# A change to a kernel

A Trainium2 kernel in raw Bass. Each change is traced through the code before it is run; then its result is given, and at the end why.

## The inputs

From the reference program:

~~~python
D_MODEL = 1024
BATCH = 1
SEQ = 256
DEPTH = 2
HEAD_DIM = 64
D_MIX = D_MODEL
A_WIDTH = D_MIX // 4
A_GROUPS = A_WIDTH // HEAD_DIM
CHUNK = 128
B_WIDTH = D_MIX // 2
B_HEADS = B_WIDTH // HEAD_DIM
DILATED_PATTERNS = ((128, 1), (512, 4), (2048, 16))
C_WIDTH = D_MIX - A_WIDTH - B_WIDTH
C_HEADS = C_WIDTH // HEAD_DIM
RET_CHUNK = 128
ROPE_BASE = 10000.0
IN_COLS = 2 * A_WIDTH + 3 * B_WIDTH + 4 * C_WIDTH
N_GROUPS = 4
EXPERTS_PER_GROUP = 4
N_EXPERTS = N_GROUPS * EXPERTS_PER_GROUP
TOP_K_INNER = 2
EXPERT_HIDDEN = D_MODEL // 2
EPS = 1e-6
kernel_name = 'hybrid_gmlp_dilated_retention_hmoe'
_drawn_inputs = setup_inputs
def setup_inputs(seed: int = 0) -> dict:
    key = jax.random.key(seed)
    ks = jax.random.split(key, 20)
    L, D = DEPTH, D_MODEL
    def nrm(k, shape, scale):
        return scale * jax.random.normal(k, shape, jnp.float32)
    return {
        'x': nrm(ks[0], (BATCH, SEQ, D), 1.0),
        'norm1': 1.0 + nrm(ks[1], (L, D), 0.05),
        'w_in': nrm(ks[2], (L, D, IN_COLS), D ** -0.5),
        'a_ln_g': 1.0 + nrm(ks[3], (L, A_WIDTH), 0.05),
        'a_ln_b': nrm(ks[4], (L, A_WIDTH), 0.02),
        'a_ws': nrm(ks[5], (L, A_GROUPS, CHUNK, CHUNK), CHUNK ** -0.5),
        'a_bs': 1.0 + nrm(ks[6], (L, A_GROUPS, CHUNK), 0.1),
        'ret_gn': 1.0 + nrm(ks[7], (L, C_WIDTH), 0.05),
        'w_out': nrm(ks[8], (L, D_MIX, D), D_MIX ** -0.5),
        'norm2': 1.0 + nrm(ks[9], (L, D), 0.05),
        'router_g': nrm(ks[10], (L, D, N_GROUPS), D ** -0.5),
        'router_gb': nrm(ks[11], (L, N_GROUPS), 0.01),
        'router_e': nrm(ks[12], (L, D, N_EXPERTS), D ** -0.5),
        'router_eb': nrm(ks[13], (L, N_EXPERTS), 0.01),
        'w_gate': nrm(ks[14], (L, N_EXPERTS, D, EXPERT_HIDDEN), D ** -0.5),
        'w_up': nrm(ks[15], (L, N_EXPERTS, D, EXPERT_HIDDEN), D ** -0.5),
        'w_down': nrm(ks[16], (L, N_EXPERTS, EXPERT_HIDDEN, D), EXPERT_HIDDEN ** -0.5),
        'final_norm': 1.0 + nrm(ks[17], (D,), 0.05),
    }
def setup_inputs(seed=0):
    import zlib
    import numpy as np
    out = dict(_drawn_inputs(seed))
    spreads = {}
    factors = {'a_ln_b': 4.402, 'router_gb': 2.902}
    for name, (base, spread) in spreads.items():
        noise = np.random.default_rng([zlib.crc32(name.encode()), seed]).standard_normal(out[name].shape)
        drawn = base * np.exp(spread * noise) if base else spread * noise
        out[name] = jnp.asarray(drawn.astype(out[name].dtype))
    for name, factor in factors.items():
        out[name] = (out[name] * factor).astype(out[name].dtype)
    return out
~~~

## The kernel

This version passes the check below. Parts that the changes do not touch are left out, as marked.

~~~python
import numpy as np
import concourse.bass as bass
from concourse import mybir
from contextlib import ExitStack
F32 = mybir.dt.float32
F32R = mybir.dt.float32r
I32 = mybir.dt.int32
ALU = mybir.AluOpType
ACT = mybir.ActivationFunctionType
AX = mybir.AxisListType
P = 128
D = 1024
SEQ = 256
DEPTH = 2
T = SEQ // P
DC = D // P
HD = 64
COLS = 512
HID = D // 2
HC = HID // P
A_W, B_W, C_W = D // 4, D // 2, D // 4
# ... lines 22 to 25 left out
GROUP = 4
GROUP_SLOTS = GROUP * P
ROUTE = GROUPS + EXPERTS
# ... lines 29 to 34 stand in the diff
for _name, _w in CONST_PARTS:
    CONST_AT[_name] = (_n, _n + _w)
    _n += _w
CONST_COLS = _n
CONST_FIRST = 2 * P
def constant_table():
    c = np.zeros((P, CONST_COLS), np.float32)
# ... lines 42 to 44 left out
    i = np.arange(P)
    put("ident", np.eye(P))
    def logc(t, s):
        d = t[:, None] - s[None, :]
        n = ((d >= 0) & (d <= 128)) * 1.0 + ((d >= 0) & (d % 4 == 0)) + ((d >= 0) & (d % 16 == 0))
        return np.where(n > 0, np.log(np.maximum(n, 1)), NEG)
    put("logc", np.concatenate([logc(i, i), logc(i + P, np.arange(SEQ))], 1))
    g = 1.0 - 2.0 ** (-5.0 - np.arange(4))
    dist = np.concatenate([i[None, :] - i[:, None], P + i[None, :] - i[:, None]], 1)
    put("decay", np.where(dist[:, None, :] >= 0, g[None, :, None] ** np.maximum(dist, 0)[:, None, :], 0) * HD ** -0.5)
    half = HD // 2
    inv = np.float32(10000.0) ** (-np.arange(half, dtype=np.float32) / np.float32(half))
    ang = (np.arange(SEQ, dtype=np.float32)[None, :] * inv.astype(np.float32)[i % half, None]).astype(np.float32)
    put("cos", np.cos(ang.astype(np.float64)))
    put("sin", np.sin(ang.astype(np.float64)))
    sw = np.zeros((P, P))
    for m in range(P):
        if m % HD < half:
# ... lines 63 to 72 left out
class Signal:
    def __init__(self, sem, turn, start=0):
        self.sem, self.turn, self.start = sem, turn, start
    def at(self, i, k):
        return i * self.turn + (k + self.start)
# ... lines 78 to 81 left out
def hybrid_trunk(nc, x_in, norm1, w_in, a_ln_g, a_ln_b, a_ws, a_bs, ret_gn, w_out, norm2, router_g, router_gb,
                 router_e, router_eb, w_gate, w_up, w_down, final_norm, table, out):
    ctx = ExitStack()
    with ctx:
        ctx.enter_context(nc.allow_non_contiguous_dma("small parameters"))
        def sb(name, shape, dt=F32):
            return ctx.enter_context(nc.sbuf_tensor(name, shape, dt))
        def signal(name, turn, start=0):
            return Signal(ctx.enter_context(nc.semaphore(name)), turn, start)
        def settle(eng):
            eng.sem_inc(settled.sem)
# ... lines 93 to 99 left out
        piece_hi = [over("piece_hi0", [P, DC, COLS], gate_a_at + 4 * 2 * DC * SEQ)]
# ... lines 101 to 103 left out
        piece_lo = [over(f"piece_lo{s}", [P, DC, COLS], down_at + 4 * s * DC * COLS) for s in range(2)]
        piece = [down_w[:, s].rearrange("p c n -> p (c n)").rearrange("p (c n) -> p c n", c=DC) for s in range(2)]
# ... lines 106 to 113 left out
        za = sb("za", [P, T, 2 * A_W])
        vgc = sb("vgc", [P, T, 2 * C_W])
        x_lo = over("x_lo", [P, T, DC, P], nc.sbuf_base - 4 * T * D)
        at = 0
# ... lines 118 to 121 left out
        qkb = shared(8 * SEQ).rearrange("p (c t) -> p c t", c=8)
        vb = shared(T * B_W).rearrange("p (t n) -> p t n", t=T)
        qkc = shared(4 * SEQ).rearrange("p (c t) -> p c t", c=4)
        rot = shared(4 * SEQ).rearrange("p (c t) -> p c t", c=4)
        probsT = shared(2 * 12 * P).rearrange("p (k b j t) -> p k b j t", k=2, b=3, j=4)
        scores = sb("scores", [P, 4, 3 * P])
        y_lo = over("y_lo", [P, D], nc.sbuf_base - 4 * D)
        work0 = sb("work0", [P, D])
        work1 = sb("work1", [P, D])
        y_hi = over("y_hi", [P, D], nc.sbuf_base - 4 * D)
        work2 = sb("work2", [P, C_W * T])
        pickT = over("pickT", [P, 2, T, P], nc.sbuf_base - 4 * C_W * T)
        ws = sb("ws", [P, 4, P])
        sgate = sb("sgate", [P, T, C_W])
        wsT = sb("wsT", [P, 4, P])
        pick = over("pick", [P, T, 2 * GROUP, SLOTS], nc.sbuf_base - 4 * T * GROUP_SLOTS)
        ln_g = sb("ln_g", [P, A_W])
        ln_b = sb("ln_b", [P, A_W])
        gn_g = sb("gn_g", [P, C_W])
# ... lines 141 to 143 left out
        rw = sb("rw", [P, DC, ROUTE])
        rb = sb("rb", [P, ROUTE])
        sumsq = sb("sumsq", [P, T])
# ... lines 147 to 153 stand in the diff
        nmax = sb("nmax", [P, 2, 8])
        denom = sb("denom", [P, 2, 8])
        rdenom = sb("rdenom", [P, 2, 8])
        gsum = sb("gsum", [P, 8])
        r = {n: sb("r_" + n, [P, T, w]) for n, w in
             [("logit", ROUTE), ("gmax", 1), ("gsh", 4), ("gexp", 4), ("gsum", 1), ("gw", 1), ("geq", 4), ("gp", 1),
              ("goh", 4), ("gpen", 4), ("sel", EXPERTS), ("m1", 1), ("eq1", EXPERTS), ("p1", 1), ("oh1", EXPERTS),
              ("sel2", EXPERTS), ("m2", 1), ("eq2", EXPERTS), ("p2", 1), ("oh2", EXPERTS), ("d", 1), ("e", 1),
              ("e1", 1), ("w1", 1), ("w2", 1), ("t1", EXPERTS), ("assign", EXPERTS), ("cw", EXPERTS),
# ... lines 163 to 167 left out
        items = sb("items", [P, 2], I32)
# ... lines 169 to 171 left out
        spread = work2[:, 0:SEQ]
        rstd_row = work2[:, SEQ:2 * SEQ]
        he, sig = work0[:, 0:HID], work0[:, HID:2 * HID]
        heT = scores.rearrange("p j s -> p (j s)")[:, 0:HID].rearrange("p (c s) -> p c s", c=HC)
        psum = ctx.enter_context(nc.psum_tensor("psum", [P, 8, 512], F32))
        def C(name):
            a, b = CONST_AT[name]
            return const[:, a:b]
        x_loaded, ident_loaded, const_loaded = [signal(n, 16) for n in ("x_loaded", "ident_loaded", "const_loaded")]
        gain1_loaded, ws_loaded = signal("gain1_loaded", 16), signal("ws_loaded", 16)
        mix_params_loaded, route_params_loaded = signal("mix_params_loaded", 16 * 4), signal("route_params_loaded", 16 * 5)
# ... lines 183 to 185 left out
        x_mixed = signal("x_mixed", T)
        squared, summed = signal("squared", 1 + T), signal("summed", 1)
        spread_ready, rstd_spread = signal("spread_ready", 1), signal("rstd_spread", 1)
# ... lines 189 to 196 stand in the diff
        probs_turned = signal("probs_turned", 2)
# ... lines 198 to 209 stand in the diff
        x_hi_ready, x_lo_ready = signal("x_hi_ready", T), signal("x_lo_ready", T)
        routed, route_args, route_exps = signal("routed", 1), signal("route_args", 1), signal("route_exps", 1)
        assigned, ranked, items_ready = signal("assigned", 1), signal("ranked", 2), signal("items_ready", 1)
# ... lines 213 to 221 left out
        gated, upped, gate_tanh = signal("gated", 2, 8), signal("upped", 2, 8), signal("gate_tanh", 1)
        gate_open = signal("gate_open", 1)
        he_ready, he_turned, heT_ready = signal("he_ready", 1), signal("he_turned", 1), signal("heT_ready", 1)
# ... lines 225 to 233 stand in the diff
        w_in_p = w_in.rearrange("l (p c) n -> l p c n", c=DC)
        w_out_p = w_out.rearrange("l (p c) n -> l p c n", c=DC)
        gate_d = w_gate.rearrange("l (q e) (p c) n -> (l q) p e c n", e=2, c=DC)
        up_d = w_up.rearrange("l (q e) (p c) n -> (l q) p e c n", e=2, c=DC)
        down_d = w_down.rearrange("l (q e) (p c) n -> (l q) p e c n", e=2, c=HC)
        BQ, BK, ZA, CQK, CVG, BV = range(6)
        PIECE_BANK = (0, 2, 0, 2, 0, 0)
        PIECE_AFTER = {ZA: BQ + 1, CQK: BK + 1, CVG: ZA + 1, BV: CVG + 1}
        PIECE_COL = {BQ: 2 * A_W, BK: 2 * A_W + B_W, CQK: 2 * A_W + 3 * B_W, ZA: 0, BV: 2 * A_W + 2 * B_W,
                     CVG: 2 * A_W + 3 * B_W + 2 * C_W}
        SPLIT = {ZA: 0, CVG: 1, BV: 2, 6: 3, 7: 4}
        HI_BUFFER = {ZA: 0, CVG: 0, BV: 1, 6: 0, 7: 1}
        HI_AFTER = {CVG: ZA + 1, BV: CQK + 1, 6: CVG + 1, 7: BV + 1}
        def part_of(k):
            t, b = k // 2, k % 2
            return slice(None), slice(4 * b, 4 * b + 4), slice(t * P, (t + 1) * P)
        block = ctx.enter_context(nc.Block())
        @block.sync
        def _(sp):
            sp.dma_start(x[:], x_in.rearrange("b (t p) d -> p (b t) d", p=P)).then_inc(x_loaded.sem, 16)
            sp.wait_ge(range_zeroed.sem, 1)
            for l in range(DEPTH):
                first = 0 if l == 0 else sp.value_load(items[0:1, 1:2], min_val=0, max_val=4 * PAIRS * DEPTH)
                def load_piece(j, src):
# ... lines 258 to 260 left out
                    else:
                        sp.wait_ge(projected.sem, projected.at(l, j - 1))
                    settle(sp)
                    sp.dma_start(piece[s], src).then_inc(piece_loaded[s].sem, 16)
                def load_halves(dst, src, loaded, used, g, q, back=0, halves=(0, 1), experts=(0, 1)):
                    for b in halves:
                        if used is not None:
                            sp.wait_ge(used.sem, used.at(g, b + 1 - back * used.turn))
# ... lines 269 to 273 left out
                        if dst is down_w:
                            part = slice(2 * b, 2 * b + 2), slice(None)
                        else:
                            part = slice(4 * b, 4 * b + 4), slice(None)
# ... lines 278 to 326 left out
        def _(pool):
            def load_mix_params(l):
# ... lines 329 to 331 left out
                for dst, src in [
                        (bs[:], a_bs[bass.ds(l, 1)].rearrange("l g t -> (l t) g")),
                        (ln_g[:], row(a_ln_g).to_broadcast([P, A_W])),
                        (ln_b[:], row(a_ln_b).to_broadcast([P, A_W])),
                        (gn_g[:], row(ret_gn).to_broadcast([P, C_W]))]:
# ... lines 337 to 347 stand in the diff
                        (gain2[:], norm2[bass.ds(l, 1)].rearrange("l (p c) -> (l p) c", c=DC)),
                        (rw[:, :, 0:GROUPS], router_g[bass.ds(l, 1)].rearrange("l (p c) n -> (l p) c n", c=DC)),
                        (rw[:, :, GROUPS:ROUTE], router_e[bass.ds(l, 1)].rearrange("l (p c) n -> (l p) c n", c=DC)),
                        (rb[:, 0:GROUPS], row(router_gb).to_broadcast([P, GROUPS])),
                        (rb[:, GROUPS:ROUTE], row(router_eb).to_broadcast([P, EXPERTS]))]:
# ... lines 353 to 385 stand in the diff
                load_mix_params(l + 1)
            pool.wait_ge(decayed.sem, decayed.at(DEPTH - 1, 1))
            pool.dma_start(C("decay"), final_norm.rearrange("(a n) -> a n", a=1).to_broadcast([P, D])).then_inc(final_loaded.sem, 16)
            pool.wait_ge(final_loaded.sem, 16)
            pool.wait_ge(summed.sem, DEPTH + 1)
            pool.tensor_tensor(work1[:], x[:, 0, :], C("decay"), ALU.mult).then_inc(gained.sem, 1)
        @block.scalar
        def _(act):
            act.dma_start(const[:, 0:CONST_FIRST], table[:, 0:CONST_FIRST]).then_inc(ident_loaded.sem, 16)
            def square(t, dst):
                act.activation(dst[:], x[:, t, :], ACT.Square, accum_out=sumsq[:, t:t + 1]).then_inc(squared.sem, 1)
            act.wait_ge(x_loaded.sem, 16)
            square(0, work0)
            act.wait_ge(piece_loaded[0].sem, 16)
            act.dma_start(const[:, CONST_FIRST:], table[:, CONST_FIRST:]).then_inc(const_loaded.sem, 16)
            for l in range(DEPTH):
                first = 0 if l == 0 else act.value_load(items[0:1, 1:2], min_val=0, max_val=4 * PAIRS * DEPTH)
                def copy_turned(bank, count):
                    t, b = bank // 2, bank % 2
                    act.wait_ge(turned.sem, turned.at(l, count))
                    act.activation(hT[:, 4 * b:4 * b + 4, t * P:(t + 1) * P], psum[:, 4 + bank, :].rearrange("p (c t) -> p c t", c=4),
                                   ACT.Copy).then_inc(turn_copied_a.sem, 1)
                def split_hi(j):
                    act.wait_ge(piece_loaded[j % 2].sem, piece_loaded[j % 2].at(l, 16 * (j // 2 + 1)))
                    if j in HI_AFTER:
                        act.wait_ge(projected.sem, projected.at(l, HI_AFTER[j]))
                    for b in range(2):
                        act.activation(piece_hi[HI_BUFFER[j]][:, 4 * b:4 * b + 4, :], piece[j % 2][:, 4 * b:4 * b + 4, :],
                                       ACT.Copy).then_inc(piece_hi_ready.sem, 1)
                def copy_piece(j, dst):
                    act.wait_ge(projected.sem, projected.at(l, j + 1))
                    act.activation(dst, psum[:, PIECE_BANK[j], :], ACT.Copy).then_inc(proj_copied_a.sem, 1)
                def exps(k):
                    act.wait_ge(masked.sem, masked.at(l, k + 1))
                    for j in range(4):
                        act.activation(scores[:, j, 0:P], scores[:, j, 0:P], ACT.Exp, bias=nmax[:, k, j:j + 1],
                                       accum_out=denom[:, k, j:j + 1])
                        ins = act.activation(scores[:, j, P:3 * P], scores[:, j, P:3 * P], ACT.Exp,
                                             bias=nmax[:, k, 4 + j:5 + j], accum_out=denom[:, k, 4 + j:5 + j])
                    ins.then_inc(exped.sem, 1)
                def copy_probs(k):
                    act.wait_ge(probs_turned.sem, probs_turned.at(l, k + 1))
                    for b in (0, 2):
                        ins = act.activation(probsT[:, k, b].rearrange("p j t -> p (j t)"), psum[:, 4 + b, :], ACT.Copy)
                    ins.then_inc(probs_copied_a.sem, 1)
                act.wait_ge(turn_copied_d.sem, turn_copied_d.at(l, DC))
                act.activation(hT_parts[0][:], hT[:], ACT.Copy).then_inc(hT_hi_ready.sem, 1)
                copy_piece(BQ, qkb[:, 0:2, :].rearrange("p c t -> p (c t)"))
                split_hi(ZA)
# ... lines 435 to 452 stand in the diff
                for k in range(4):
                    act.wait_ge(turned.sem, turned.at(l, 5 + k))
                    act.activation(hT_parts[0][part_of(k)], psum[:, 4 + k, :].rearrange("p (c t) -> p c t", c=4),
                                   ACT.Copy).then_inc(hT_hi_ready.sem, 1)
                split_hi(7)
                for t in range(T):
                    act.wait_ge(x_mixed.sem, x_mixed.at(l, t + 1))
                    square(t, (work0, work1)[t])
                    copy_turned(2 * t, 9 + 2 * t)
                    copy_turned(2 * t + 1, 10 + 2 * t)
                    act.activation(x_hi[:, t], x[:, t, :].rearrange("p (q c) -> p c q", c=DC), ACT.Copy).then_inc(x_hi_ready.sem, 1)
                act.wait_ge(route_args.sem, route_args.at(l, 1))
                act.activation(r["gexp"][:], r["gsh"][:], ACT.Exp)
                act.activation(r["e"][:], r["d"][:], ACT.Exp).then_inc(route_exps.sem, 1)
                last = act.alloc_register(f"act_last{l}")
                def copy_pick(g0, i):
                    act.wait_ge(pick_turned.sem, pick_turned.item(g0, i, 1))
                    act.activation(slot_scales[:, i % 2, :], psum[:, 5, 0:2], ACT.Copy)
                    act.activation(pickT[:, i % 2].rearrange("p t n -> p (t n)"), psum[:, 4, 0:SEQ], ACT.Copy).then_inc(pickT_ready.sem, 1)
                def copy_tokens(g0, q):
                    for c in range(DC):
                        act.wait_ge(gathered.sem, gathered.group(g0, q, c + 1))
                        act.activation(xT[:, c, :], psum[:, 4 + c % 2, :], ACT.Copy, scale=gain2[:, c:c + 1]).then_inc(xT_ready.sem, 1)
                def item(g0, i):
                    act.wait_ge(pickT_ready.sem, pickT_ready.item(g0, i, 1))
                    act.wait_ge(gated.sem, gated.item(g0, i, 2))
                    act.activation(sig, psum[:, 0, :], ACT.Tanh, scale=slot_scales[:, i % 2, 0:1]).then_inc(gate_tanh.sem, 1)
                    act.wait_ge(he_turned.sem, he_turned.item(g0, i, 1))
                    act.activation(heT.rearrange("p c n -> p (c n)"), psum[:, 0, :], ACT.Copy).then_inc(heT_ready.sem, 1)
# ... lines 482 to 485 left out
                    for n, summed_up in ((0, y_summed.item(g0, i, 1)), (1, downed.item(g0, i, 2))):
                        act.wait_ge((y_summed, downed)[n].sem, summed_up)
                        act.activation(y_hi[:, n * COLS:(n + 1) * COLS], psum[:, 2 + n, :], ACT.Copy).then_inc(y_hi_ready.sem, 1)
# ... lines 489 to 499 left out
                square(0, work0)
            act.wait_ge(gained.sem, 1)
            act.wait_ge(last_rstd.sem, 1)
            act.activation(h[:, 0, :], work1[:], ACT.Copy, scale=rstd[:, 0:1]).then_inc(out_ready[0].sem, 1)
        @block.tensor
        def _(pe):
# ... lines 506 to 508 left out
            ident = C("ident")
# ... lines 510 to 512 left out
            for l in range(DEPTH):
                prev = 0 if l == 0 else pe.value_load(items[0:1, 1:2], min_val=0, max_val=4 * PAIRS * DEPTH)
                def turn(src, t):
# ... lines 516 to 523 left out
                    pe.wait_ge(piece_loaded[j % 2].sem, piece_loaded[j % 2].at(l, 16 * (j // 2 + 1)))
                def three_products(j, o, t, wait=False):
                    w = piece_hi[HI_BUFFER[j]], piece_lo[j % 2]
# ... lines 527 to 536 stand in the diff
                    return ins
                def project(j, between=None):
                    w, bank = piece[j % 2], PIECE_BANK[j]
                    piece_arrived(j)
                    if j in PIECE_AFTER:
                        pe.wait_ge(proj_copied_a.sem, proj_copied_a.at(l, PIECE_AFTER[j]))
                        pe.wait_ge(proj_copied_d.sem, proj_copied_d.at(l, PIECE_AFTER[j]))
                    if j in (BQ, BK, CQK):
                        for m in range(4):
                            o = psum[:, bank + m // 2, (m % 2) * SEQ:(m % 2 + 1) * SEQ]
# ... lines 547 to 550 left out
                            if m == 3:
                                ins.then_inc(projected.sem, 1)
                    else:
# ... lines 554 to 558 left out
                        ins.then_inc(projected.sem, 1)
                def score(k):
                    pe.wait_ge(proj_copied_a.sem, proj_copied_a.at(l, BK + 1))
                    pe.wait_ge(proj_copied_d.sem, proj_copied_d.at(l, BK + 1))
# ... lines 563 to 601 left out
                pe.matmul(psum[:, 3, 0:SEQ], C("ones"), spread, start=True, stop=True).then_inc(rstd_spread.sem, 1)
                project(BQ)
                pe.wait_ge(const_loaded.sem, 16)
# ... lines 605 to 614 left out
                pe.wait_ge(proj_copied_a.sem, proj_copied_a.at(l, CQK + 1))
                pe.wait_ge(proj_copied_d.sem, proj_copied_d.at(l, CQK + 1))
# ... lines 617 to 636 left out
                pe.wait_ge(vn_ready.sem, vn_ready.at(l, 1))
# ... lines 638 to 642 left out
                pe.wait_ge(proj_copied_a.sem, proj_copied_a.at(l, BV + 2))
# ... lines 644 to 666 left out
                pe.matmul(psum[:, 1, 16:32], C("ones"), asg[:, 0, :], start=False, stop=True).then_inc(ranked.sem, 1)
                pe.matmul(psum[:, 2, 0:EXPERTS], C("ones"), asg[:, 0, :], start=True, stop=False)
                pe.matmul(psum[:, 2, 0:EXPERTS], C("ones"), asg[:, 1, :], start=False, stop=True).then_inc(ranked.sem, 1)
# ... lines 670 to 702 left out
                def item(g0, i):
                    o = i % 2
                    halves = (g0 >> 1) + i // 2
                    for bank, w, loaded, turn_of, done in ((0, gate_w[o], gate_loaded[o], halves, gated), (1, up_w, up_loaded, g0 + i, upped)):
                        for c in range(DC):
                            if bank == 0 and i % GROUP == 0:
                                pe.wait_ge(xT_ready.sem, xT_ready.group(g0, i // GROUP, c + 1))
                            if c % 4 == 0:
                                pe.wait_ge(loaded[c // 4].sem, loaded[c // 4].at(turn_of, loaded[0].turn))
# ... lines 712 to 757 left out
                    scatter(g0, PAIRS - 1)
        @block.vector
# ... lines 760 to 767 stand in the diff
                    link(V.tensor_tensor(newton[:, 0:m], newton[:, 0:m], y0, ALU.mult))
                    ins = V.scalar_tensor_tensor(rstd[:, 0:m], newton[:, 0:m], 1.5, y0, ALU.add, ALU.mult)
# ... lines 770 to 780 left out
            def square():
                V.tensor_tensor_reduce(out=h[:, 1, :], in0=x[:, 1, :], in1=x[:, 1, :], scale=1.0, scalar=0.0,
                                       op0=ALU.mult, op1=ALU.add, accum_out=sumsq[:, 1:2]).then_inc(summed.sem, 1)
# ... lines 784 to 787 left out
            for l in range(DEPTH):
                step = [0]
                def link(ins):
                    step[0] += 1
                    ins.then_inc(v_step.sem, 1)
                    dve.wait_ge(v_step.sem, v_step.at(l, step[0]))
                def split_lo(j, b):
                    part = slice(None), slice(4 * b, 4 * b + 4)
                    dve.wait_ge(piece_hi_ready.sem, piece_hi_ready.at(l, 2 * SPLIT[j] + b + 1))
                    V.tensor_tensor(piece_lo[j % 2][part], piece[j % 2][part], piece_hi[HI_BUFFER[j]][part].bitcast(F32),
                                    ALU.subtract).then_inc(piece_split.sem, 1)
                def copy_piece(j, dst):
                    dve.wait_ge(projected.sem, projected.at(l, j + 1))
                    V.tensor_copy(dst, psum[:, PIECE_BANK[j] + 1, :]).then_inc(proj_copied_d.sem, 1)
# ... lines 802 to 824 left out
                def pick_group(g0, q):
                    cols = slice(2 * GROUP * q, 2 * GROUP * (q + 1))
                    dve.wait_ge(pick_turned.sem, pick_turned.item(g0, GROUP * q, 0))
                    for t in range(T):
                        V.tensor_tensor(pick[:, t], C("slot").unsqueeze(1).to_broadcast([P, 2 * GROUP, SLOTS]),
                                        r["rank"][:, t, cols].unsqueeze(2).to_broadcast([P, 2 * GROUP, SLOTS]), ALU.is_equal).then_inc(picked.sem, 1)
                def cut_ranks(g0, q):
                    rk = r["rank"][:, :, 2 * GROUP * q:2 * GROUP * (q + 1)]
                    dve.wait_ge(picked.sem, picked.group(g0, q + l, T))
                    V.tensor_scalar(rk, rk, -float(SLOTS), None, ALU.add).then_inc(ranks_cut.sem, 1)
# ... lines 835 to 837 left out
                link(V.tensor_scalar(meansq[:, 0:T], sumsq[:], 1.0 / D, EPS, ALU.mult, ALU.add))
                link(inverse_roots(T, link))
                V.tensor_tensor(spread.rearrange("p (t q) -> p t q", t=T), C("ident").unsqueeze(1).to_broadcast([P, T, P]),
                                rstd[:, 0:T].unsqueeze(2).to_broadcast([P, T, P]), ALU.mult).then_inc(spread_ready.sem, 1)
# ... lines 842 to 844 left out
                link(V.tensor_copy(rstd_row, psum[:, 3, 0:SEQ]))
# ... lines 846 to 852 left out
                dve.wait_ge(const_loaded.sem, 16)
                dve.wait_ge(hT_hi_ready.sem, hT_hi_ready.at(l, 1))
                V.tensor_tensor(hT_parts[1][:], hT[:], hT_parts[0][:].bitcast(F32), ALU.subtract).then_inc(hT_split.sem, 1)
                copy_piece(BQ, qkb[:, 2:4, :].rearrange("p c t -> p (c t)"))
                dve.wait_ge(ws_turned.sem, ws_turned.at(l, 1))
                V.tensor_tensor(wsT[:], psum[:, 7, :].rearrange("p (g t) -> p g t", g=4),
                                C("causal").unsqueeze(1).to_broadcast([P, 4, P]), ALU.mult).then_inc(ws_masked.sem, 1)
                split_lo(ZA, 0)
                copy_piece(BK, qkb[:, 6:8, :].rearrange("p c t -> p (c t)"))
                split_lo(ZA, 1)
# ... lines 863 to 896 stand in the diff
                split_lo(BV, 1)
                dve.wait_ge(inner_ready.sem, inner_ready.at(l, 1))
                dve.wait_ge(probs_turned.sem, probs_turned.at(l, 2))
                dec = C("decay").rearrange("p (j t) -> p j t", j=4)
                for j, bank in ((0, 2), (2, 6)):
                    link(V.tensor_tensor(scores[:, j:j + 2, 0:SEQ], psum[:, bank:bank + 2, 0:SEQ], dec[:, j:j + 2, :], ALU.mult))
                    ins = V.tensor_tensor(scores[:, j:j + 2, SEQ:SEQ + P], psum[:, bank:bank + 2, SEQ:SEQ + P],
                                          dec[:, j:j + 2, 0:P], ALU.mult)
# ... lines 905 to 935 stand in the diff
                                    hT_parts[0][part_of(k)].bitcast(F32), ALU.subtract).then_inc(turn_copied_d.sem, 1)
                split_lo(7, 0)
                split_lo(7, 1)
                for n in range(2):
                    for t in range(T):
                        dve.wait_ge(out_done.sem, out_done.at(l, n * T + t + 1))
                        xs = x[:, t, n * COLS:(n + 1) * COLS]
                        ins = V.tensor_tensor(xs, psum[:, 2 * t + n, :], xs, ALU.add)
# ... lines 944 to 948 left out
                link(V.tensor_scalar(meansq[:, 0:T], sumsq[:], 1.0 / D, EPS, ALU.mult, ALU.add))
                inverse_roots(T, link).then_inc(rstd_ready.sem, 1)
                dve.wait_ge(rstd_ready.sem, rstd_ready.at(l, 1))
                def split_x(t):
                    dve.wait_ge(x_hi_ready.sem, x_hi_ready.at(l, t + 1))
                    V.tensor_tensor(x_lo[:, t], x[:, t, :].rearrange("p (q c) -> p c q", c=DC), x_hi[:, t].bitcast(F32),
                                    ALU.subtract).then_inc(x_lo_ready.sem, 1)
# ... lines 956 to 961 left out
                both(lambda t: V.scalar_tensor_tensor(r["logit"][:, t, :], psum[:, 0, t * ROUTE:(t + 1) * ROUTE], rstd[:, t:t + 1],
                                                      rb[:], ALU.mult, ALU.add))
# ... lines 964 to 982 left out
                V.tensor_tensor(R["assign"], R["oh1"], R["oh2"], ALU.add).then_inc(assigned.sem, 1)
                V.tensor_tensor(R["d"], R["m2"], R["m1"], ALU.subtract).then_inc(route_args.sem, 1)
# ... lines 985 to 991 left out
                    link(V.tensor_reduce(R["gsum"], R["gexp"], AX.X, ALU.add))
# ... lines 993 to 996 left out
                    link(V.tensor_tensor(R["w2"], R["w1"], R["e"], ALU.mult))
# ... lines 998 to 1013 left out
                def add_items(g0, i):
                    for n in range(2):
                        for t in range(T):
# ... lines 1017 to 1019 left out
                            V.tensor_tensor(xs, psum[:, 6 + t, :], xs, ALU.add).then_inc(x_added.sem, 1)
                def item(g0, i):
                    dve.wait_ge(gate_tanh.sem, gate_tanh.item(g0, i, 1))
                    V.scalar_tensor_tensor(sig, sig, 1.0, psum[:, 0, :], ALU.add, ALU.mult).then_inc(gate_open.sem, 1)
# ... lines 1024 to 1031 left out
                    for n in range(2):
                        dve.wait_ge(y_hi_ready.sem, y_hi_ready.item(g0, i, n + 1))
                        ys = slice(n * COLS, (n + 1) * COLS)
                        V.tensor_tensor(y_lo[:, ys], psum[:, 2 + n, :], y_hi[:, ys].bitcast(F32), ALU.subtract).then_inc(y_lo_ready.sem, 1)
# ... lines 1036 to 1052 left out
            step = [0]
            def link(ins):
                step[0] += 1
                ins.then_inc(v_last.sem, 1)
                dve.wait_ge(v_last.sem, step[0])
# ... lines 1058 to 1081 left out
~~~

## The check

Each version is built for the chip and then run in the instruction-level simulator with its race detector on. The run must end, and the outputs must be finite and agree with the reference within bounds. A version can fail by a data race, a semaphore race, a deadlock, NaN or inf, wrong values, a read of memory that it has not written, or a refusal by the build. The simulator fills memory that was never written with NaN and refuses most reads of bytes that still belong to an earlier tile.

## Change 1, to the kernel above

~~~diff
--- before.py
+++ after.py
@@ -29,6 +29,7 @@
 EPS = 1e-6
 NEG = -1e30
 ROOT_MAGIC = float(0x5f3759df)
+GELU_CUBE = 0.044715
 CONST_PARTS = [("ident", P), ("ones", P), ("logc", 3 * P), ("decay", 4 * 2 * P), ("cos", SEQ), ("sin", SEQ), ("swap", P),
                ("before", P), ("slot", SLOTS), ("prio", EXPERTS), ("causal", P)]
 CONST_AT, _n = {}, 0
@@ -147,7 +148,6 @@
         meansq = sb("meansq", [P, 8])
         rstd = sb("rstd", [P, 8])
         newton = sb("newton", [P, 8])
-        half_bits = sb("half_bits", [P, 8], I32)
         guess_bits = sb("guess_bits", [P, 8], I32)
         stats = sb("stats", [P, T, 6])
         moments = sb("moments", [P, T, 2])
@@ -189,8 +189,7 @@
         turned = signal("turned", 12)
         turn_copied_a, turn_copied_d = signal("turn_copied_a", 4), signal("turn_copied_d", DC + 4)
         hT_hi_ready, hT_split = signal("hT_hi_ready", 5), signal("hT_split", 1)
-        piece_hi_ready, piece_split = signal("piece_hi_ready", 10), signal("piece_split", 8)
-        piece6_split = signal("piece6_split", 2)
+        piece_hi_ready, piece_split = signal("piece_hi_ready", 10), signal("piece_split", 10)
         projected = signal("projected", 6)
         proj_copied_a, proj_copied_d = signal("proj_copied_a", 7), signal("proj_copied_d", 5)
         scored, masked, exped = signal("scored", 2), signal("masked", 2), signal("exped", 2)
@@ -198,12 +197,10 @@
         probs_copied_a, probs_copied_d = signal("probs_copied_a", 2), signal("probs_copied_d", 2)
         attended, attn_stored = signal("attended", 2), signal("attn_stored", 2)
         swapped, swap_read, rotated = signal("swapped", 1), signal("swap_read", 1), signal("rotated", 1)
-        cos_done = signal("cos_done", 1)
         inner_ready, decayed = signal("inner_ready", 1), signal("decayed", 1)
         retained = signal("retained", 1)
-        gelu_arg, gelu_exp, gelu_rec = [signal(n, 1) for n in ("gelu_arg", "gelu_exp", "gelu_rec")]
-        gelu_done, ln_scaled, vn_ready = signal("gelu_done", 1), signal("ln_scaled", 1), signal("vn_ready", 1)
-        silu_exp, silu_rec, sgate_ready = [signal(n, 1) for n in ("silu_exp", "silu_rec", "sgate_ready")]
+        gelu_squared, gelu_arg, gelu_tanh = [signal(n, 1) for n in ("gelu_squared", "gelu_arg", "gelu_tanh")]
+        vn_ready, silu_tanh = signal("vn_ready", 1), signal("silu_tanh", 1)
         spatial_done = signal("spatial_done", 1)
         out_done = signal("out_done", 2 * T)
         rstd_ready = signal("rstd_ready", 1)
@@ -225,9 +222,9 @@
         downed, y_summed = signal("downed", 2, 8), signal("y_summed", 1)
         y_hi_ready, y_lo_ready = signal("y_hi_ready", 2), signal("y_lo_ready", 2, 2)
         scattered, x_added = signal("scattered", 4), signal("x_added", 4, 2)
-        VSTEPS, GSTEPS = 108, 4
+        VSTEPS = 106
         v_step = signal("v_step", VSTEPS)
-        v_last, g_step = signal("v_last", 0), signal("g_step", GSTEPS)
+        v_last = signal("v_last", 0)
         gained, last_rstd = signal("gained", 1), signal("last_rstd", 1)
         out_ready, out_stored = [signal(f"out_ready{t}", 1) for t in range(T)], [signal(f"out_stored{t}", 16) for t in range(T)]
         final_loaded = signal("final_loaded", 16)
@@ -337,11 +334,6 @@
                     pool.dma_start(dst, src).then_inc(mix_params_loaded.sem, 16)
             load_mix_params(0)
             for l in range(DEPTH):
-                step = [0]
-                def link(ins):
-                    step[0] += 1
-                    ins.then_inc(g_step.sem, 1)
-                    pool.wait_ge(g_step.sem, g_step.at(l, step[0]))
                 pool.wait_ge(summed.sem, summed.at(l, 1))
                 row = lambda a: a[bass.ds(l, 1), :]
                 for dst, src in [
@@ -353,33 +345,6 @@
                     pool.dma_start(dst, src).then_inc(route_params_loaded.sem, 16)
                 pool.wait_ge(route_params_loaded.sem, route_params_loaded.at(l, route_params_loaded.turn))
                 pool.tensor_tensor(rw[:], rw[:], gain2[:].unsqueeze(2).to_broadcast([P, DC, ROUTE]), ALU.mult).then_inc(rw_scaled.sem, 1)
-                zf = za.rearrange("p t n -> p (t n)")
-                pool.wait_ge(proj_copied_a.sem, proj_copied_a.at(l, ZA + 1))
-                pool.wait_ge(proj_copied_d.sem, proj_copied_d.at(l, ZA + 1))
-                link(pool.tensor_tensor(work0[:], zf, zf, ALU.mult))
-                settle(pool)
-                link(pool.tensor_scalar(work0[:], work0[:], 0.044715, 1.0, ALU.mult, ALU.add))
-                pool.tensor_tensor(work0[:], work0[:], zf, ALU.mult).then_inc(gelu_arg.sem, 1)
-                pool.wait_ge(gelu_rec.sem, gelu_rec.at(l, 1))
-                pool.tensor_tensor(zf, zf, work1[:], ALU.mult).then_inc(gelu_done.sem, 1)
-                pool.wait_ge(proj_copied_a.sem, proj_copied_a.at(l, CQK + 1))
-                pool.wait_ge(proj_copied_d.sem, proj_copied_d.at(l, CQK + 1))
-                pool.wait_ge(const_loaded.sem, 16)
-                pool.tensor_tensor(rot[:], qkc[:], C("cos").unsqueeze(1).to_broadcast([P, 4, SEQ]), ALU.mult).then_inc(cos_done.sem, 1)
-                pool.wait_ge(ln_scaled.sem, ln_scaled.at(l, 1))
-                pool.wait_ge(mix_params_loaded.sem, mix_params_loaded.at(l, mix_params_loaded.turn))
-                v = za[:, :, A_W:2 * A_W]
-                link(pool.tensor_tensor(v, v, ln_g[:].unsqueeze(1).to_broadcast([P, T, A_W]), ALU.mult))
-                pool.tensor_tensor(v, v, ln_b[:].unsqueeze(1).to_broadcast([P, T, A_W]), ALU.add).then_inc(vn_ready.sem, 1)
-                pool.wait_ge(silu_rec.sem, silu_rec.at(l, 1))
-                w2 = work2.rearrange("p (t n) -> p t n", t=T)
-                link(pool.tensor_tensor(sgate[:], vgc[:, :, C_W:2 * C_W], w2, ALU.mult))
-                pool.tensor_tensor(sgate[:], sgate[:], gn_g[:].unsqueeze(1).to_broadcast([P, T, C_W]), ALU.mult).then_inc(sgate_ready.sem, 1)
-                for b in range(2):
-                    part = slice(None), slice(4 * b, 4 * b + 4)
-                    pool.wait_ge(piece_hi_ready.sem, piece_hi_ready.at(l, 2 * SPLIT[6] + b + 1))
-                    pool.tensor_tensor(piece_lo[0][part], piece[0][part], piece_hi[HI_BUFFER[6]][part].bitcast(F32),
-                                       ALU.subtract).then_inc(piece6_split.sem, 1)
                 if l == DEPTH - 1:
                     break
                 pool.wait_ge(turned.sem, turned.at(l, 8))
@@ -435,18 +400,23 @@
                 copy_piece(BK, qkb[:, 4:6, :].rearrange("p c t -> p (c t)"))
                 exps(0)
                 copy_piece(ZA, za[:, 0, :])
+                act.wait_ge(proj_copied_d.sem, proj_copied_d.at(l, ZA + 1))
+                act.wait_ge(proj_copied_a.sem, proj_copied_a.at(l, ZA + 1))
+                act.activation(work0[:], za.rearrange("p t n -> p (t n)"), ACT.Square).then_inc(gelu_squared.sem, 1)
                 copy_probs(0)
                 act.wait_ge(gelu_arg.sem, gelu_arg.at(l, 1))
-                act.activation(work1[:], work0[:], ACT.Exp, scale=-2.0 * float(np.sqrt(2.0 / np.pi))).then_inc(gelu_exp.sem, 1)
+                act.activation(work1[:], work0[:], ACT.Tanh, scale=GELU_CUBE * float(np.sqrt(2.0 / np.pi))).then_inc(gelu_tanh.sem, 1)
                 split_hi(CVG)
-                copy_piece(CQK, qkc[:, 0:2, :].rearrange("p c t -> p (c t)"))
+                act.wait_ge(projected.sem, projected.at(l, CQK + 1))
+                act.activation(qkc.rearrange("p c t -> p (c t)"), psum[:, PIECE_BANK[CQK]:PIECE_BANK[CQK] + 2, :].rearrange("p b n -> p (b n)"),
+                               ACT.Copy).then_inc(proj_copied_a.sem, 1)
                 exps(1)
                 split_hi(BV)
                 copy_piece(CVG, vgc[:, 0, :])
                 copy_probs(1)
                 act.wait_ge(proj_copied_d.sem, proj_copied_d.at(l, CVG + 1))
                 act.wait_ge(proj_copied_a.sem, proj_copied_a.at(l, CVG + 1))
-                act.activation(work2.rearrange("p (t n) -> p t n", t=T), vgc[:, :, C_W:2 * C_W], ACT.Exp, scale=-1.0).then_inc(silu_exp.sem, 1)
+                act.activation(work2.rearrange("p (t n) -> p t n", t=T), vgc[:, :, C_W:2 * C_W], ACT.Tanh, scale=0.5).then_inc(silu_tanh.sem, 1)
                 split_hi(6)
                 copy_piece(BV, vb[:, 0, :])
                 act.activation(vb[:, 1, :], psum[:, PIECE_BANK[BV] + 1, :], ACT.Copy).then_inc(proj_copied_a.sem, 1)
@@ -527,10 +497,7 @@
                     parts = ((0, 0), (1, 0), (0, 1))
                     for c in range(DC):
                         if wait and c % 4 == 0:
-                            if j == 6:
-                                pe.wait_ge(piece6_split.sem, piece6_split.at(l, c // 4 + 1))
-                            else:
-                                pe.wait_ge(piece_split.sem, piece_split.at(l, 2 * min(SPLIT[j], 3) + c // 4 + 1))
+                            pe.wait_ge(piece_split.sem, piece_split.at(l, 2 * SPLIT[j] + c // 4 + 1))
                         for n, (a, b) in enumerate(parts):
                             ins = pe.matmul(o, hT_parts[a][:, c, t * P:(t + 1) * P], w[b][:, c, :], start=(c == 0 and n == 0),
                                             stop=(c == DC - 1 and n == len(parts) - 1))
@@ -760,8 +727,7 @@
         def _(dve):
             V = nc.vector
             def inverse_roots(m, link):
-                link(V.tensor_scalar(half_bits[:, 0:m], meansq[:, 0:m].bitcast(I32), 1, None, ALU.logical_shift_right))
-                link(V.tensor_scalar(guess_bits[:, 0:m], half_bits[:, 0:m], -1.0, ROOT_MAGIC, ALU.mult, ALU.add))
+                link(V.tensor_scalar(guess_bits[:, 0:m], meansq[:, 0:m].bitcast(I32), -0.5, ROOT_MAGIC, ALU.mult, ALU.add))
                 y0 = guess_bits[:, 0:m].bitcast(F32)
                 for n in range(3):
                     link(V.scalar_tensor_tensor(newton[:, 0:m], y0, -0.5, meansq[:, 0:m], ALU.mult, ALU.mult))
@@ -863,34 +829,39 @@
                 mask(0)
                 copy_piece(ZA, za[:, 1, :])
                 copy_probs(0)
-                dve.wait_ge(gelu_exp.sem, gelu_exp.at(l, 1))
-                link(V.tensor_scalar(work1[:], work1[:], 1.0, None, ALU.add))
-                V.reciprocal(work1[:], work1[:]).then_inc(gelu_rec.sem, 1)
+                zf = za.rearrange("p t n -> p (t n)")
+                dve.wait_ge(gelu_squared.sem, gelu_squared.at(l, 1))
+                V.scalar_tensor_tensor(work0[:], work0[:], 1.0 / GELU_CUBE, zf, ALU.add, ALU.mult).then_inc(gelu_arg.sem, 1)
                 split_lo(CVG, 0)
-                copy_piece(CQK, qkc[:, 2:4, :].rearrange("p c t -> p (c t)"))
+                dve.wait_ge(gelu_tanh.sem, gelu_tanh.at(l, 1))
+                link(V.scalar_tensor_tensor(zf, work1[:], 1.0, zf, ALU.add, ALU.mult))
+                dve.wait_ge(projected.sem, projected.at(l, CQK + 1))
+                V.tensor_tensor(rot[:], psum[:, PIECE_BANK[CQK]:PIECE_BANK[CQK] + 2, :].rearrange("p b (c t) -> p (b c) t", c=2),
+                                C("cos").unsqueeze(1).to_broadcast([P, 4, SEQ]), ALU.mult).then_inc(proj_copied_d.sem, 1)
                 split_lo(CVG, 1)
                 mask(1)
                 partner = work1.rearrange("p (c t) -> p c t", c=4)
-                dve.wait_ge(gelu_done.sem, gelu_done.at(l, 1))
                 dve.wait_ge(swapped.sem, swapped.at(l, 1))
                 V.tensor_tensor(partner, psum[:, 2:4, :].rearrange("p b (c t) -> p (b c) t", c=2),
                                 C("sin").unsqueeze(1).to_broadcast([P, 4, SEQ]), ALU.mult).then_inc(swap_read.sem, 1)
                 dve.wait_ge(swap_read.sem, swap_read.at(l, 1))
-                dve.wait_ge(cos_done.sem, cos_done.at(l, 1))
+                dve.wait_ge(proj_copied_d.sem, proj_copied_d.at(l, CQK + 1))
                 V.tensor_tensor(rot[:], rot[:], partner, ALU.add).then_inc(rotated.sem, 1)
                 for t in range(T):
                     link(V.bn_stats(stats[:, t, :], za[:, t, A_W:2 * A_W]))
                 for t in range(T):
                     settle(dve)
                     link(V.bn_aggr(moments[:, t, :], stats[:, t, :]))
-                link(V.tensor_scalar(meansq[:, 0:T], moments[:, :, 1], EPS, None, ALU.add))
+                link(V.tensor_scalar(meansq[:, 0:T], moments[:, :, 1], 4 * EPS, None, ALU.add))
                 link(inverse_roots(T, link))
                 for t in range(T):
                     v = za[:, t, A_W:2 * A_W]
                     ins = V.tensor_scalar(v, v, moments[:, t, 0:1], rstd[:, t:t + 1], ALU.subtract, ALU.mult)
-                    if t < T - 1:
-                        link(ins)
-                ins.then_inc(ln_scaled.sem, 1)
+                    link(ins)
+                v = za[:, :, A_W:2 * A_W]
+                dve.wait_ge(mix_params_loaded.sem, mix_params_loaded.at(l, mix_params_loaded.turn))
+                link(V.tensor_tensor(v, v, ln_g[:].unsqueeze(1).to_broadcast([P, T, A_W]), ALU.mult))
+                V.tensor_tensor(v, v, ln_b[:].unsqueeze(1).to_broadcast([P, T, A_W]), ALU.add).then_inc(vn_ready.sem, 1)
                 split_lo(BV, 0)
                 copy_piece(CVG, vgc[:, 1, :])
                 copy_probs(1)
@@ -905,31 +876,33 @@
                     if j == 0:
                         link(ins)
                 ins.then_inc(decayed.sem, 1)
-                dve.wait_ge(silu_exp.sem, silu_exp.at(l, 1))
-                link(V.tensor_scalar(work2[:], work2[:], 1.0, None, ALU.add))
-                V.reciprocal(work2[:], work2[:]).then_inc(silu_rec.sem, 1)
+                dve.wait_ge(silu_tanh.sem, silu_tanh.at(l, 1))
+                link(V.scalar_tensor_tensor(sgate[:], work2.rearrange("p (t n) -> p t n", t=T), 1.0, vgc[:, :, C_W:2 * C_W], ALU.add, ALU.mult))
+                link(V.tensor_tensor(sgate[:], sgate[:], gn_g[:].unsqueeze(1).to_broadcast([P, T, C_W]), ALU.mult))
+                split_lo(6, 0)
                 dve.wait_ge(retained.sem, retained.at(l, 1))
                 o = psum[:, 2, :].rearrange("p (k d) -> p k d", d=HD)
                 cen = work1[:, 0:512].rearrange("p (k d) -> p k d", d=HD)
                 sq = work1[:, 512:1024].rearrange("p (k d) -> p k d", d=HD)
                 link(V.tensor_reduce(gsum[:], o, AX.X, ALU.add))
-                link(V.tensor_scalar(gsum[:], gsum[:], 1.0 / HD, None, ALU.mult))
-                link(V.tensor_tensor(cen, o, gsum[:].unsqueeze(2).to_broadcast([P, 8, HD]), ALU.subtract))
+                link(V.scalar_tensor_tensor(cen, gsum[:].unsqueeze(2).to_broadcast([P, 8, HD]), -1.0 / HD, o, ALU.mult, ALU.add))
                 link(V.tensor_tensor(sq, cen, cen, ALU.mult))
                 link(V.tensor_reduce(gsum[:], sq, AX.X, ALU.add))
                 link(V.tensor_scalar(meansq[:], gsum[:], 1.0 / HD, EPS, ALU.mult, ALU.add))
                 link(inverse_roots(8, link))
                 link(V.tensor_tensor(cen, cen, rstd[:].unsqueeze(2).to_broadcast([P, 8, HD]), ALU.mult))
-                dve.wait_ge(sgate_ready.sem, sgate_ready.at(l, 1))
-                link(V.tensor_tensor(h[:, :, A_W + B_W:D], work1[:, 0:512].rearrange("p (t n) -> p t n", t=T), sgate[:], ALU.mult))
+                link(V.scalar_tensor_tensor(h[:, :, A_W + B_W:D], work1[:, 0:512].rearrange("p (t n) -> p t n", t=T), 0.5, sgate[:],
+                                            ALU.mult, ALU.mult))
                 dve.wait_ge(spatial_done.sem, spatial_done.at(l, 1))
                 w0 = work0[:, 0:T * A_W].rearrange("p (t g d) -> p t g d", t=T, g=4)
                 for t in range(T):
                     link(V.tensor_tensor(w0[:, t], psum[:, 3, t * A_W:(t + 1) * A_W].rearrange("p (g d) -> p g d", g=4),
                                          bs[:].unsqueeze(2).to_broadcast([P, 4, HD]), ALU.add))
-                link(V.tensor_tensor(h[:, :, 0:A_W], work0[:, 0:T * A_W].rearrange("p (t n) -> p t n", t=T), za[:, :, 0:A_W], ALU.mult))
+                link(V.scalar_tensor_tensor(h[:, :, 0:A_W], work0[:, 0:T * A_W].rearrange("p (t n) -> p t n", t=T), 0.5, za[:, :, 0:A_W],
+                                            ALU.mult, ALU.mult))
                 for k in range(2):
                     store_attention(k, 4 + k)
+                split_lo(6, 1)
                 for k in range(4):
                     dve.wait_ge(hT_hi_ready.sem, hT_hi_ready.at(l, 2 + k))
                     V.tensor_tensor(hT_parts[1][part_of(k)], psum[:, 4 + k, :].rearrange("p (c t) -> p c t", c=4),
~~~

### Trace

1. The hunks in order.
- Constants: GELU_CUBE is added and `half_bits` goes.
- Signals: `piece_split` turn 8→10, and `piece6_split`, `cos_done`, `gelu_exp/rec/done`, `ln_scaled`, `silu_exp/rec`, `sgate_ready` and `g_step` go. `gelu_squared`, `gelu_tanh` and `silu_tanh` arrive. VSTEPS 108→106.
- Pool: loses GELU, the cos product, the LN affine, sgate and the piece 6 split.
- Scalar: gains Square on `za`→`work0` and Tanh in place of Exp, and copies CQK banks 2 and 3 into `qkc` in one activation.
- Tensor: every split wait is on `piece_split`.
- Vector: one link fewer in `inverse_roots`; new GELU steps; `rot` comes straight from PSUM banks 2 and 3; LN affine, sgate and `split_lo(6, …)`; 0.5 factors.

2. Does VSTEPS match the links? Four `inverse_roots` calls per layer (norm1, LN, retention, norm2) lose one link each: −4. GELU had one link and has one: 0. LN had one (t=0) and now has two plus the `ln_g` link: +2. Silu had one and has two: +1. The `gsum` scaling goes: −1. The sum is −2, so 108→106 agrees. The closing call uses `v_last` with its own running count.

3. Do the `piece_split` counts hold? Vector order is ZA 1,2; CVG 3,4; BV 5,6; piece 6 7,8; piece 7 9,10. Tensor waits for `2 * SPLIT[j] + c // 4 + 1`: j=6 gives 7,8 and j=7 gives 9,10. Turn 10 makes layer 1 start at 10. `piece_lo[0]` for piece 6 was last read by CVG products; `split_hi(6)` waits for CVG projected through `HI_AFTER`, and `split_lo` waits for that `piece_hi_ready`. The overwrite is ordered.

4. Could the moved split deadlock? Vector stops at `split_lo(6, 0)` for `piece_hi_ready` 7. Scalar produces it right after `silu_tanh`, whose waits are proj_copied CVG+1 on both engines: Vector's was already made earlier on Vector, and the other is Scalar's own copy. Nothing on Scalar between those points needs a later Vector step. `split_lo(6, 1)` comes after `store_attention` and before the hT splits; count 8 is produced by the same Scalar loop. No cycle shows.

5. Does the new GELU handshake close? Vector: ZA copy, `copy_probs(0)`, wait `gelu_squared`, then `gelu_arg`. Scalar: ZA copy, wait for both ZA halves, Square, `copy_probs(0)`, wait `gelu_arg`, Tanh. Both `copy_probs(0)` wait only on Tensor's `probs_turned`. Vector then needs the first CVG hi half, which Scalar makes after Tanh, followed by `gelu_tanh`, already raised. Vector's overwrite of `zf` follows Scalar's Square (via `gelu_squared`) and its own reader (via the Tanh chain). `partner` overwrites `work1` after the linked `zf` step has read it.

6. Are the values the same? `work0` = (x²+1/c)x, and Tanh's scale c·√(2/π) gives √(2/π)(x+cx³). Then `zf` = 2·gelu. LN on doubled data has four times the variance, and `4 * EPS` preserves the result. The other half receives 0.5 at `h`. Silu: x(1+tanh(x/2)) = 2·silu, halved at `h`. `cen` = −sum/64 + o is the centred value. Root guess: −0.5·bits + magic replaces shift and negate; the integer passes through fp32 either way, and three Newton steps follow.

7. Are operands legal? `cen` has one PSUM input and an SBUF broadcast; `rot` has one PSUM input and the SBUF cos table. Vector waits `const_loaded` early and `mix_params_loaded` before `ln_g`. `gn_g` is covered by that same wait.

8. Are parameter overwrites still guarded? Pool reloads them after `turned.at(l, 8)`, which follows the turning of `h`, hence Vector's last uses of `bs`, `ln_g`, `ln_b` and `gn_g`. The decay table is still guarded by `decayed`.

9. `settle` only increments `settled`, so Pool's lost call was one such increment; no printed line waits on `settled`.

10. The CQK evacuation changes bank ownership. Formerly Scalar read bank 2 and Vector read bank 3 (`PIECE_BANK[j] + 1`). Now Scalar does `act.wait_ge(projected.sem, projected.at(l, CQK + 1))` and reads `psum[:, PIECE_BANK[CQK]:PIECE_BANK[CQK] + 2, :]`, banks 2 and 3, all 128 partitions. Vector does `dve.wait_ge(projected.sem, projected.at(l, CQK + 1))` and reads the same two banks. Does any edge order the two reads?

11. Before its copy Scalar needs `gelu_arg`, the CVG load and projected CQK. Before its product Vector needs `gelu_tanh`, CVG hi half 0 and projected CQK. `proj_copied_a` is raised by Scalar's copy, but Vector does not wait on it; `proj_copied_d` is raised by Vector's product, but Scalar does not wait on it at CQK+1 before the copy. In layer 0 projected reaches 4 and both may start; in layer 1 it is 10 and the same holds. While Scalar is on CVG half 1, Vector is on `split_lo(CVG, 0)`, with the `zf` step next, so the two can arrive close together.

12. Is a pair of reads harmless? For data contents, yes. For the bank, no: the Trainium skill's PSUM page says that ScalarE and VectorE touching one bank and quadrant at once raise a collision, reads against reads included, with wrong data returned, and that hardware does not arbitrate. Each read covers 1024 columns per partition and walks bank 2, then bank 3, so overlap is easy. Whether the race detector reports a read pair is not printed; the check does name a PSUM bank conflict as a data race.

13. Remaining places. Tensor's next write to banks 2 and 3 (the swap) comes after both proj_copied waits at CQK+1, so the write side is ordered. `qkc` is now wholly Scalar's and Tensor waits `proj_copied_a`. `rot` += `partner` waits `proj_copied_d` at CQK+1. `sgate` reuses bytes shared with `pick`, whose Tensor readers belong to the previous layer and precede this layer's projections.

14. Weighing: counts, values and handshakes close. The one open fault is the unordered Scalar and Vector access to banks 2 and 3 for CQK, in both layers. The forecast is a PSUM bank conflict reported as a data race, with the doubt that a detector may ignore two reads.

Verdict before the run: it fails with a data race (chance of passing: 45 in 100).

### Result

The version failed with a data race.

~~~text
PsumBankConflict: PSUM bank conflict (core 0): Activation READ(psum) and the earlier DVE READ(psum) both use PSUM bank 2, partitions 0-31, and nothing orders them: the earlier instruction is DVE instruction #54 and engine Activation is only synchronized with DVE instructions through #51.
Prior Instruction I-4730 : DVE TensorTensor wait:S[projected]>=4 out=[dt.float32@gate_b_set+4096:[[8192, 128], [1, 1024]]] in=[dt.float32@psum_set+1024:[[4096, 128], [1, 1024]], dt.float32@const_set+1664:[[2640, 128], [0, 4], [1, 256]]] op=AluOpType.mult  update:S[proj_copied_d]++1
Current Instruction I-732 : ACT Activation wait:S[projected]>=4 out=[dt.float32@gate_b_set+3072:[[8192, 128], [1, 1024]]] in=[dt.float32@psum_set+1024:[[4096, 128], [1, 1024]], 0, 1, 0] func=ActivationFunctionType.Copy  update:S[proj_copied_a]++1
~~~

## Trying a fix

Steps 10 to 12 found this fault: DVE instruction #54, the `rot` product, and Scalar's `qkc` copy I-732 both read bank 2 after `projected` 4. Activation is synchronized only through DVE #51. One engine has to wait for the other's `CQK` read; Vector can take that wait.

~~~diff
--- before.py
+++ after.py
@@ -837,4 +837,5 @@
                 link(V.scalar_tensor_tensor(zf, work1[:], 1.0, zf, ALU.add, ALU.mult))
                 dve.wait_ge(projected.sem, projected.at(l, CQK + 1))
+                dve.wait_ge(proj_copied_a.sem, proj_copied_a.at(l, CQK + 1))
                 V.tensor_tensor(rot[:], psum[:, PIECE_BANK[CQK]:PIECE_BANK[CQK] + 2, :].rearrange("p b (c t) -> p (b c) t", c=2),
                                 C("cos").unsqueeze(1).to_broadcast([P, 4, SEQ]), ALU.mult).then_inc(proj_copied_d.sem, 1)
~~~

Scalar's copy is the fourth increment of `proj_copied_a`, after BQ, BK and ZA, so Vector's read now follows it on banks 2 and 3 in both layers. Before that copy Scalar needs only `gelu_arg`, the CVG load and Tensor's projections, none of which needs a later Vector step, so no deadlock is expected. No count changes. The remaining risk is a second conflict or an unordered reuse of memory, hidden so far, in the many moved steps. Chance of passing: 82 in 100.

The patched version passed the check.

The run confirms the wait: the conflict is gone, and no second fault showed in the simulator; the patched version was not run on a chip. The patch cures the fault, keeps both two-bank reads and gives up any overlap between them. The forecast's "Scalar needs only `gelu_arg`, the CVG load and Tensor's projections" is false: `exps(0)` also waits for `masked`, the Square for `proj_copied_d`, and `copy_probs(0)` for `probs_turned`. The first two come from Vector steps before the new wait; the third is a Tensor signal that Vector's own `copy_probs(0)` already waits for before the new wait. That Tensor's projections need no later Vector step rests partly on Tensor lines left out; the run did end.

## Why change 1 failed

The deciding rule comes from the Trainium skill's PSUM page: ScalarE and VectorE reads of one bank and quadrant at the same time collide, even read against read, and colliding reads mostly return wrong data. On a chip an overlap would therefore raise an error and could return wrong data; this kernel was not run on one. Before the change each engine read its own bank, and the cos product read `qkc` in SBUF.

The trace in hindsight. Steps 10 to 12 decided it. Recounted: four fewer root links, +2, +1 and -1 give 106; the piece 6 splits are 7 and 8; `projected` is 4, then 10. In the patched version the `proj_copied_a` wait is for 4, then 11, since its turn is 7. One clause is false: step 12 says that the check names a PSUM bank conflict as a data race, but the printed check lists a data race and does not mention banks. The result settles step 12's doubt: the detector does object to two reads. Step 13's swap rested on Tensor lines left out, though Vector's printed read of `psum[:, 2:4, :]` supports it.

To carry over. When a change merges per-bank PSUM copies or moves an operand read from SBUF to PSUM, list which engines read or write each bank and quadrant, and find what orders every two accesses to it from different engines, reads against reads included. A shared wait on the producer orders neither reader against the other.
